# A change to a kernel

A Trainium2 kernel in raw Bass. Each change is traced through the code before it is run; then its result is given, and at the end why.

## The inputs

From the reference program:

~~~python
D_MODEL = 1024
BATCH = 1
SEQ = 512
DEPTH = 2
GLA_HEADS = 4
GLA_DK = D_MODEL // 2 // GLA_HEADS
GLA_DV = D_MODEL // GLA_HEADS
GLA_GATE_RANK = 16
GLA_TAU = 16.0
GLA_CHUNK = 64
SWA_HEADS = 16
SWA_KV_HEADS = 2
SWA_HD = 64
WINDOW = 128
SWA_BLOCK = 128
N_BUCKETS = 32
MAX_DISTANCE = 128
PEER_HEADS = 8
PEER_NKEYS = 128
PEER_NEXPERTS = PEER_NKEYS * PEER_NKEYS
PEER_QDIM = 256
PEER_TOPK = 16
PEER_TOKEN_BLOCK = 128
EPS = 1e-6
GLA_QK_W = GLA_HEADS * GLA_DK
GLA_V_W = GLA_HEADS * GLA_DV
SWA_Q_W = SWA_HEADS * SWA_HD
SWA_KV_W = SWA_KV_HEADS * SWA_HD
SPLIT_SIZES = (GLA_QK_W, GLA_QK_W, GLA_V_W, GLA_GATE_RANK, GLA_V_W, SWA_Q_W, SWA_KV_W, SWA_KV_W, D_MODEL, D_MODEL)
IN_W = GLA_QK_W * 2 + GLA_V_W * 2 + GLA_GATE_RANK + SWA_Q_W + SWA_KV_W * 2 + D_MODEL * 2
kernel_name = 'hybrid_gla_swa_peer_block'
_drawn_inputs = setup_inputs
def setup_inputs(seed: int = 0) -> dict:
    key = jax.random.key(seed)
    ks = jax.random.split(key, 21)
    f32 = jnp.float32
    nrm = lambda k, shape, s: jax.random.normal(k, shape, f32) * s
    L, D = DEPTH, D_MODEL
    return {
        'x': nrm(ks[0], (BATCH, SEQ, D), 1.0),
        'c': nrm(ks[1], (BATCH, D), 1.0),
        'w_ada': nrm(ks[2], (L, D, 6 * D), 0.5 * D ** -0.5),
        'b_ada': nrm(ks[3], (L, 6 * D), 0.02),
        'norm1_g': 1.0 + nrm(ks[4], (L, D), 0.02),
        'w_in': nrm(ks[5], (L, D, IN_W), D ** -0.5),
        'gla_gate_w2': nrm(ks[6], (L, GLA_GATE_RANK, GLA_QK_W), GLA_GATE_RANK ** -0.5),
        'gla_gate_b': nrm(ks[7], (L, GLA_QK_W), 0.1),
        'gla_norm_g': 1.0 + nrm(ks[8], (L, GLA_DV), 0.02),
        'swa_qnorm_g': 1.0 + nrm(ks[9], (L, SWA_HD), 0.02),
        'swa_knorm_g': 1.0 + nrm(ks[10], (L, SWA_HD), 0.02),
        'swa_sinks': nrm(ks[11], (L, SWA_HEADS), 0.5),
        'rel_bias': nrm(ks[12], (N_BUCKETS, SWA_HEADS), 0.2),
        'w_up_a': nrm(ks[13], (L, GLA_V_W, D), GLA_V_W ** -0.5),
        'w_up_b': nrm(ks[14], (L, SWA_Q_W, D), SWA_Q_W ** -0.5),
        'w_out': nrm(ks[15], (L, D, D), D ** -0.5),
        'norm2_g': 1.0 + nrm(ks[16], (L, D), 0.02),
        'peer_wq': nrm(ks[17], (L, D, PEER_HEADS * PEER_QDIM), D ** -0.5),
        'peer_subkeys': nrm(ks[18], (L, 2, PEER_NKEYS, PEER_QDIM // 2), (PEER_QDIM // 2) ** -0.5),
        'peer_u': nrm(ks[19], (L, PEER_NEXPERTS, D), D ** -0.5),
        'peer_v': nrm(ks[20], (L, PEER_NEXPERTS, D), 1.0),
    }
def setup_inputs(seed=0):
    import zlib
    import numpy as np
    out = dict(_drawn_inputs(seed))
    spreads = {}
    factors = {'gla_norm_g': 3.495, 'swa_qnorm_g': 7.51, 'swa_knorm_g': 6.515, 'swa_sinks': 53.692}
    for name, (base, spread) in spreads.items():
        noise = np.random.default_rng([zlib.crc32(name.encode()), seed]).standard_normal(out[name].shape)
        drawn = base * np.exp(spread * noise) if base else spread * noise
        out[name] = __import__('jax').numpy.asarray(drawn.astype(out[name].dtype))
    for name, factor in factors.items():
        out[name] = (out[name] * factor).astype(out[name].dtype)
    return out
~~~

## The kernel

This version passes the check below. Parts that the changes do not touch are left out, as marked.

~~~python
from contextlib import ExitStack
import numpy as np
import concourse.bass as bass
from concourse import mybir
ALU = mybir.AluOpType
ACT = mybir.ActivationFunctionType
F32 = mybir.dt.float32
F32R = mybir.dt.float32r
U32 = mybir.dt.uint32
AX_X = mybir.AxisListType.X
P = 128
DEPTH, SEQ, D = 2, 512, 1024
TT = SEQ // P
KC = D // P
GH, DK, DV, CHUNK = 4, 128, 256, 64
SH, HD = 16, 64
EPS = 1e-6
NEG = -1.0e30
LOWEST = -3.0e38
# ... lines 20 to 26 stand in the diff
U_VE = U_U + NK
N_SPLIT = U_VE + NK
N_ADA1 = 2 * KC
N_ADA2 = N_ADA - N_ADA1
RAW = 4
ORDER_OF = []
for _l in range(DEPTH):
# ... lines 34 to 36 left out
    for _m in range(U_MIXB + 2, U_OUT + 2, 2):
        _o += [("w", _m), ("w", _m + 1)]
        if _l < DEPTH - 1:
            _o += [("a", _m - U_MIXB - 2), ("a", _m - U_MIXB - 1)]
    _o += [("w", m) for m in range(U_OUT + 2, U_WQ + 2)]
# ... lines 42 to 47 stand in the diff
ORDER = {m: n for n, (m, _) in enumerate(COLUMN_UNITS)}
DONE = {}
for _m, _e in COLUMN_UNITS:
    DONE[_m] = (_e, sum(1 for k, e in COLUMN_UNITS if e == _e and k <= _m))
# ... lines 52 to 57 stand in the diff
    i = np.arange(P)
    c[:, C_IDENT:C_IDENT + P] = np.eye(P)
    c[:, C_IOTA:C_IOTA + P] = i[None, :]
    c[:, C_SCAN:C_SCAN + SEQ] = (np.arange(SEQ) % CHUNK != 0)[None, :]
    same = i[:, None] // CHUNK == i[None, :] // CHUNK
# ... lines 63 to 68 stand in the diff
    dist = 255 - np.arange(384)
    return np.broadcast_to(np.where((dist >= 0) & (dist < 128), 0.0, NEG), (P, 384)).astype(np.float32)
def bucket_onehot():
    dist = 255 - np.arange(384)
# ... lines 73 to 80 left out
class Chain:
    def __init__(self, eng, sem):
        self.eng, self.sem, self.n, self.off = eng, sem, 0, 0
    def __call__(self, ins):
        self.n += 1
        ins.then_inc(self.sem, 1)
        self.eng.wait_ge(self.sem, self.off + self.n)
    def enter(self, i, per):
        self.saved, self.per = self.n, per
        self.off, self.n = i * per + self.saved, 0
    def leave(self, count):
        assert self.n == self.per, self.n
        self.off, self.n = 0, self.saved + count * self.per
# ... lines 94 to 101 stand in the diff
    x = at("x", 0, [P, TT, D])
    raw = at("raw", 16, [P, RAW, 1024])
# ... lines 104 to 107 left out
    const = at("const", 80, [P, N_CONST])
    grow = at("grow", 84.5, [P, 2, D])
# ... lines 110 to 113 left out
    Z = 94.875
# ... lines 115 to 147 left out
    part = at("part", Z + 8, [P, 2, SEQ])
# ... lines 149 to 161 left out
    best = at("best", Z + 68, [P, TT, PH, TOPK])
# ... lines 163 to 165 left out
    picked = at("picked", Z + 73, [P, 3, PICKS])
    gden = at("gden", Z + 74.5, [P, 16])
    match = at("match", Z + 76, [P, PH * TOPK, TOPK])
    pair_s = at("pair_s", Z + 84, [P, TT, 2, P])
# ... lines 170 to 187 stand in the diff
    band = at("band", 48, [P, SH, 384])
    ident = const[:, C_IDENT:C_IDENT + P]
    iota = const[:, C_IOTA:C_IOTA + P]
    with ExitStack() as ctx:
        ps = ctx.enter_context(nc.psum_tensor("ps", [P, 8, 512], F32))
        def sem(name):
            return ctx.enter_context(nc.semaphore(name))
        raw_loaded = [sem(f"raw_loaded{b}") for b in range(RAW)]
        ada_used, hi_ready, lo_ready, unit_used = sem("ada_used"), sem("hi_ready"), sem("lo_ready"), sem("unit_used")
        c_loaded, ada_first_loaded = sem("c_loaded"), [sem(f"ada_first_loaded{b}") for b in range(4)]
        col_act, col_dve, row_done = sem("col_act"), sem("col_dve"), sem("row_done")
# ... lines 199 to 207 left out
        x_ready, root_mm, spread_ready = sem("x_ready"), sem("root_mm"), sem("spread_ready")
        gate_mm, soft, decay, decay_exp, keys_ready, tail_mm, tail_ready = (
            sem("gate_mm"), sem("soft"), sem("decay"), sem("decay_exp"),
            sem("keys_ready"), sem("tail_mm"), sem("tail_ready"))
        attn_mm, attn_ready, upd_mm, state_ready, o_mm, o_sq, o_ms, o_rstd, o_done = (
            sem("attn_mm"), sem("attn_ready"), sem("upd_mm"), sem("state_ready"), sem("o_mm"), sem("o_sq"),
            sem("o_ms"), sem("o_rstd"), sem("o_done"))
        tr_mm, tr_hi, tr_done = sem("tr_mm"), sem("tr_hi"), sem("tr_done")
        sq_ready, sq_mm, sq_inv, sq_root, sqk_ready, vs_mm, vs_ready = (
            sem("sq_ready"), sem("sq_mm"), sem("sq_inv"), sem("sq_root"), sem("sqk_ready"), sem("vs_mm"), sem("vs_ready"))
        logit_mm, logit_ready, prob_ready, pT_mm, pT_ready, os_mm, os_ready = (
            sem("logit_mm"), sem("logit_ready"), sem("prob_ready"), sem("pT_mm"), sem("pT_ready"), sem("os_mm"),
            sem("os_ready"))
# ... lines 221 to 239 stand in the diff
        def _(sp):
            def load(place, b):
# ... lines 242 to 260 stand in the diff
            sp.dma_start(mask_s[:], mask_in).then_inc(consts_loaded, 16)
            sp.dma_start(const[:], const_in).then_inc(consts_loaded, 16)
            sp.dma_start(cols[:], cols_in).then_inc(consts_loaded, 16)
            sp.dma_start(x[:], x_in).then_inc(x_loaded, 16)
            for n in range(N_ADA1):
                if n == 12:
                    for h in range(SH):
# ... lines 268 to 275 stand in the diff
                sp.dma_start(rows[:], rows_in[l]).then_inc(params_loaded, 16)
                load_listed(l, 0, RAW)
                if l == 0:
                    sp.wait_ge(band_stored, 16 * SH)
                sp.dma_start(w2[:], w2_in[l]).then_inc(w2_loaded, 16)
# ... lines 281 to 290 left out
                for h in range(SH - 4):
                    load_listed(l, at_head, at_head + 3)
                    at_head += 3
                    sp.wait_ge(bias_free, l * 13 + h + 2)
                    load_bias(h + 4)
                queries = PLACE[l]["w", U_WQ + RAW] - START[l]
                load_listed(l, at_head, queries)
                sp.wait_ge(h_ready, (2 * l + 2) * KC)
                sp.dma_start(sub_raw[:], sub_in[l]).then_inc(sub_loaded, 16)
                load_listed(l, queries, queries + RAW)
# ... lines 301 to 341 stand in the diff
            sp.wait_ge(out_stored, 16 * TT)
        @block.scalar
        def _(act):
            step = Chain(act, act_step)
            def copy(o, i):
                return act.activation(o, i, ACT.Copy)
            def split_at(l, m, r, s, b):
                act.wait_ge(raw_loaded[b], (r + 1) * 16)
# ... lines 350 to 357 stand in the diff
                act.wait_ge(unit_used, used(l, m))
# ... lines 359 to 365 left out
                elif m in (U_V + 3, U_V + 7):
                    dh = (m - U_V) // 4
                    copy(v_g[:, :, dh * 512:dh * 512 + 512], ps[:, 4:8, :]).then_inc(row_done, 1)
                elif m in (U_R + 3, U_R + 7):
                    dh = (m - U_R) // 4
# ... lines 371 to 425 left out
            def transposed_hi(dst, count):
                for c in range(KC):
                    act.wait_ge(tr_mm, count + c + 1)
# ... lines 429 to 435 stand in the diff
            for l in range(DEPTH):
# ... lines 437 to 521 left out
                for m in range(U_WQ, U_U):
                    n = m - U_WQ
                    act.wait_ge(unit_used, used(l, m))
# ... lines 525 to 527 left out
                    copy(q_hi[:, n % 2, :], ps[:, ORDER[m] % 2, :]).then_inc(qhi_ready, 1)
# ... lines 529 to 545 stand in the diff
                for tt in range(TT):
                    def gate_exp(b):
                        if b == 1:
# ... lines 549 to 596 stand in the diff
                s = b % 2 if s is None else s
# ... lines 598 to 626 stand in the diff
                o = ps[0:width, bank, :]
                for c in range(KC):
# ... lines 629 to 633 left out
                    mm = pe.matmul(o, w_hi[:, s, w], mov_lo[:, c, :], start=False, stop=c == KC - 1)
                mm.then_inc(unit_used, 1)
            def row_unit(q, bank0, s, sta_hi, sta_lo):
                for kk in range(2):
                    w = slice(kk * 512, kk * 512 + 512)
                    for tt in range(TT):
                        t = slice(tt * P, tt * P + P)
                        first, last = q == 0 and kk == 0, q == 3 and kk == 1
                        o = ps[:, bank0 + tt, :]
                        pe.matmul(o, sta_hi[:, 2 * q + kk, t], w_hi[:, s, w], start=first, stop=False)
                        pe.matmul(o, sta_hi[:, 2 * q + kk, t], w_lo[:, s, w], start=False, stop=False)
# ... lines 645 to 651 stand in the diff
                    if eng == "act":
                        pe.wait_ge(col_act, l * ACT_DONE + count)
# ... lines 654 to 656 left out
            def unit(l, m):
                if m in ORDER:
# ... lines 659 to 668 left out
                            ready = dict(arriving=tr_done, before=l * 2 * KC + KC)
# ... lines 670 to 676 stand in the diff
            def norm(k):
                for c in range(KC):
# ... lines 679 to 682 left out
                    for tt in range(TT):
                        mm = pe.transpose(ps[:, 4 + c % 4, tt * P:(tt + 1) * P], xn[:, tt, c * P:(c + 1) * P], ident)
                    mm.then_inc(xT_mm, 1)
            def transposed(src, count):
                for c in range(KC):
                    if c >= 4:
                        pe.wait_ge(tr_done, count + c - 3)
                    for tt in range(TT):
# ... lines 691 to 697 stand in the diff
                    pe.wait_ge(band_out, h - 1)
                pe.matmul(ps[:, h % 2, 0:384], rel[:, h:h + 1].to_broadcast([32, P]), onehot[:], start=True, stop=True
                          ).then_inc(band_mm, 1)
            for l in range(DEPTH):
# ... lines 702 to 704 left out
                pe.wait_ge(w2_loaded, (l + 1) * 16)
                pe.wait_ge(col_act, l * ACT_DONE + DONE[U_LR][1])
                def gate(h):
# ... lines 708 to 833 left out
                for m in range(U_MIXB + 1, U_OUT):
                    unit(l, m)
                    if m == U_MIXB + 1:
                        pe.wait_ge(diag_ready, l + 1)
                        for j in range(16):
                            mm = pe.matmul(ps[:, 4 + j // 4, j % 4 * P:j % 4 * P + P], const[:, C_ONES:C_ONES + P],
                                           diag[:, j, :], start=True, stop=True)
# ... lines 841 to 847 stand in the diff
                        pe.wait_ge(row_dve, l + 1)
                    row_unit(q, 4, m % 2, h_hi, h_lo)
                norm(2 * l + 1)
                def score(n):
# ... lines 852 to 857 left out
                    for tt in range(TT):
# ... lines 859 to 862 left out
                        mm = pe.matmul(o, q_lo[:, n % 2, t], sub_hi[:, k], start=False, stop=True)
                    mm.then_inc(score_mm, 1)
# ... lines 865 to 868 left out
                score(15)
# ... lines 870 to 921 stand in the diff
            tt_op = dve.tensor_tensor
            def settle(ins):
                step(ins)
                dve.sem_inc(fence, 1)
            def norm(k, before_scale=None):
# ... lines 927 to 936 left out
                for c in range(0, KC + 2, 2):
                    if c < KC:
# ... lines 939 to 941 left out
                        dve.tensor_scalar(hf[:, c % 4, :], ps[:, 4 + c % 4, :], mod[:, scale0 + c:scale0 + c + 1],
                                          mod[:, shift0 + c:shift0 + c + 1], ALU.mult, ALU.add).then_inc(hf_ready, 1)
# ... lines 944 to 946 left out
            def norm_lo(k, c):
                dve.wait_ge(hhi_ready, k * KC + c + 1)
                tt_op(h_lo[:, c, :], hf[:, c % 4, :], h_hi[:, c, :].bitcast(F32), ALU.subtract).then_inc(h_ready, 1)
            def transposed_lo(dst, hi, count):
# ... lines 951 to 957 stand in the diff
                tt_op(band[:, h, :], ps[:, h % 2, 0:384], mask_s[:], ALU.add).then_inc(band_out, 1)
            def modulation_unit(w, row, n):
                dve.tensor_tensor_reduce(w, w, row[:], 1.0, 0.0, ALU.mult, ALU.add, accum_out=mod[:, n:n + 1]
                                         ).then_inc(ada_used, 1)
            def streamed_modulation(l, n):
                place = PLACE[l]["a", n]
                dve.wait_ge(raw_loaded[place % RAW], 16 * (place // RAW + 1))
                modulation_unit(raw[:, place % RAW, :], silu_row, n)
            def first_modulation():
                dve.wait_ge(silu_ready, 1)
                for n in range(N_ADA1):
# ... lines 969 to 1000 left out
            for l in range(DEPTH):
# ... lines 1002 to 1174 left out
                with dve.Fori(0, PH) as i:
# ... lines 1176 to 1178 left out
                    for tt in range(TT):
                        ins = tt_op(cand[:, tt, :].rearrange("p (a b) -> p a b", a=TOPK),
                                    s1[:, tt, :].unsqueeze(2).to_broadcast([P, TOPK, TOPK]),
                                    s2[:, tt, :].unsqueeze(1).to_broadcast([P, TOPK, TOPK]), ALU.add)
                    settle(ins)
                    top16(lambda j: cand[:, j, :], lambda j: rest[:, j, :], lambda j: pair_t[:, j, 0, :],
                          lambda j: pair_i[:, j, 0, :], TT)
# ... lines 1186 to 1196 stand in the diff
                        if b == 0:
# ... lines 1198 to 1205 stand in the diff
                            if side == 0:
                                step(dve.tensor_scalar(half_i[:], src, 4, None, ALU.logical_shift_right))
# ... lines 1208 to 1210 left out
                            step(tt_op(match[:], iota16, half_f[:].unsqueeze(2).to_broadcast([P, PICKS, TOPK]),
                                       ALU.is_equal))
# ... lines 1213 to 1293 stand in the diff
_INS = ["stream", "x", "c", "cols", "rows", "w2", "sub", "rel", "onehot", "mask", "const"]
def lay_out(x, c, w_ada, b_ada, norm1_g, w_in, gla_gate_w2, gla_gate_b, gla_norm_g, swa_qnorm_g, swa_knorm_g,
# ... lines 1296 to 1305 left out
    stream = np.empty((N_ADA1 + START[DEPTH], P, 1024), f)
# ... lines 1307 to 1309 left out
    row = np.empty((DEPTH, P, DV + SH), f)
    at = np.cumsum([0, 512, 512, 1024, 16, 1024, 1024, 128, 128, 1024, 1024])
# ... lines 1312 to 1316 left out
        for gate, up in ((ga, w_up_a[l]), (gb, w_up_b[l])):
            units.append(np.stack([columns(gate), columns(up)], 1).reshape(2 * KC, P, 1024))
        units += [rows(w_out[l]), columns(peer_wq[l])]
        split = np.concatenate(units)
        for (kind, k), place in PLACE[l].items():
# ... lines 1322 to 1331 left out
        row[l] = np.concatenate([gla_norm_g[l], swa_sinks[l]])[None, :]
# ... lines 1333 to 1352 left out
~~~

## The check

Each version is built for the chip and then run in the instruction-level simulator with its race detector on. The run must end, and the outputs must be finite and agree with the reference within bounds. A version can fail by a data race, a semaphore race, a deadlock, NaN or inf, wrong values, a read of memory that it has not written, or a refusal by the build. The simulator fills memory that was never written with NaN and refuses most reads of bytes that still belong to an earlier tile.

## Change 1, to the kernel above

~~~diff
--- before.py
+++ after.py
@@ -20,7 +20,7 @@
 GLA_TAU = 16.0
 PH, NK, TOPK = 8, 128, 16
 PICKS = PH * TOPK
-GT = 64
+VB = 6
 N_ADA = 6 * KC
 U_Q, U_K, U_LR, U_V, U_R, U_SQ, U_SK, U_SV, U_MIXA, U_MIXB = 0, 4, 8, 9, 17, 25, 33, 35, 36, 52
 U_OUT, U_WQ, U_U = 68, 76, 92
@@ -42,6 +42,7 @@
     ORDER_OF.append(_o + [("w", m) for m in range(U_WQ + 2, N_SPLIT)])
 START = [sum(len(o) for o in ORDER_OF[:_l]) for _l in range(DEPTH + 1)]
 PLACE = [{u: START[_l] + p for p, u in enumerate(ORDER_OF[_l])} for _l in range(DEPTH)]
+SLOT = [{u: p - NK * _l for u, p in PLACE[_l].items()} for _l in range(DEPTH)]
 COLUMN_UNITS = ([(m, "act") for m in range(U_Q, U_V)] + [(m, "act") for m in range(U_SQ, U_MIXA)]
                 + [(m, "act" if m % 2 == 0 else "dve") for m in range(U_MIXA, U_OUT)]
                 + [(m, "dve") for m in range(U_WQ, U_U)] + [(m, "act") for m in range(U_U, U_VE)])
@@ -52,6 +53,7 @@
 ACT_DONE = sum(1 for _, e in COLUMN_UNITS if e == "act")
 DVE_DONE = sum(1 for _, e in COLUMN_UNITS if e == "dve")
 C_IDENT, C_IOTA, C_SCAN, C_CAUSAL, C_HEADS, C_ONES, N_CONST = 0, 128, 256, 768, 896, 1024, 1152
+C_TOKEN = C_HEADS + 64
 V_N1, V_N2, V_BADA, V_GB, V_QN, V_KN, N_COLS = 0, 8, 16, 64, 68, 69, 70
 def constants():
     c = np.zeros((P, N_CONST), np.float32)
@@ -63,6 +65,7 @@
     c[:, C_CAUSAL:C_CAUSAL + P] = same & (i[:, None] <= i[None, :])
     c[:, C_HEADS + 18] = (i < HD) / HD
     c[:, C_HEADS + 19] = (i >= HD) / HD
+    c[:, C_TOKEN:C_TOKEN + TT] = i[:, None] + P * np.arange(TT)[None, :]
     c[:, C_ONES:C_ONES + P] = 1.0
     return c
 def band_mask():
@@ -94,8 +97,9 @@
 def trunk(nc, stream, x_in, c_in, cols_in, rows_in, w2_in, sub_in, rel_in, onehot_in, mask_in, const_in,
           out):
     band_d = nc.dram_tensor("band_bias", (SH, P * 384), F32, kind="Internal").ap()
-    act_d = nc.dram_tensor("expert_act", (NK, P, SEQ), F32, kind="Internal").ap()
-    gate_d = nc.dram_tensor("expert_gate", (SEQ // GT, P, NK, GT), F32, kind="Internal").ap()
+    act_d = nc.dram_tensor("expert_act", (NK * P * SEQ, 1), F32, kind="Internal").ap()
+    act_units = act_d.rearrange("(i j t) o -> i j (t o)", i=NK, j=P)
+    down_d = [nc.dram_tensor(f"expert_down{l}", (NK * P, D), F32, kind="Internal").ap() for l in range(DEPTH)]
     base = (nc.sbuf_base + 31) // 32 * 32
     def at(name, kb, shape, dt=F32):
         return nc.alloc_sbuf_tensor_at(name, shape, dt, offset=base + int(kb * 1024))
@@ -170,18 +174,13 @@
     pair_t = at("pair_t", Z + 88, [P, TT, 2, TOPK])
     pair_i = at("pair_i", Z + 88.5, [P, TT, 2, TOPK], U32)
     pair_r = at("pair_r", Z + 89, [P, TT, 2, P])
-    g_round = at("g_round", Z + 14, [P, TT, P], F32R)
-    idxT = at("idxT", Z + 100, [P, TT, 4, P])
-    gatebuf = at("gatebuf", Z + 36, [P, 2, NK, GT])
-    hot_j = at("hot_j", Z + 0, [P, 2, 4, P], F32R)
-    hot_i = at("hot_i", Z + 4, [P, 2, 4, 2, P], F32R)
-    pick = at("pick", Z + 12, [P, 4, P])
-    same_i = at("same_i", Z + 108, [P, 2, 4, P])
-    y = at("y", Z + 0, [P, TT, D])
-    g_hi = at("g_hi", Z + 16, [P, 2, 8, SEQ], F32R)
-    g_lo = at("g_lo", Z + 48, [P, 2, 8, SEQ], F32R)
-    a_in = at("a_in", Z + 80, [P, 4, 2, SEQ])
-    g_in = at("g_in", Z + 96, [P, 4, SEQ // GT, 2, GT])
+    e_act = at("e_act", Z + 100, [P, TT, PICKS], U32)
+    e_row = at("e_row", Z + 102, [P, TT, PICKS], U32)
+    gate = at("gate", Z + 104, [P, TT, PICKS])
+    acts = at("acts", Z + 106, [P, TT, PICKS])
+    e_id = at("e_id", Z + 75, [P, PICKS])
+    down = [at(f"down{b}", Z + 4 * b, [P, D]) for b in range(VB)]
+    y = at("y", Z + 24, [P, 2, D])
     rel = at("rel", Z + 96, [32, SH])
     onehot = at("onehot", Z + 96.5, [32, 384])
     mask_s = at("mask_s", Z + 98, [P, 384])
@@ -221,19 +220,16 @@
         mixed_sum, mixed_hi, mixed_ready, row_dve = sem("mixed_sum"), sem("mixed_hi"), sem("mixed_ready"), sem("row_dve")
         sub_loaded, subhi_ready, sub_ready, qhi_ready, score_mm, score_ready = (
             sem("sub_loaded"), sem("subhi_ready"), sem("sub_ready"), sem("qhi_ready"), sem("score_mm"), sem("score_ready"))
-        gexp_in, gexp, picked_ready, pick_mm, ghi_ready, idx_ready = (
-            sem("gexp_in"), sem("gexp"), sem("picked_ready"), sem("pick_mm"), sem("ghi_ready"), sem("idx_ready"))
-        hot_ready, hot_used, gate_ready, gate_stored = (sem("hot_ready"), sem("hot_used"), sem("gate_ready"),
-                                                        [sem("gate_stored0"), sem("gate_stored1")])
+        gexp_in, gexp, index_ready, gate_ready = sem("gexp_in"), sem("gexp"), sem("index_ready"), sem("gate_ready")
         gel_stored = [sem("gel_stored0"), sem("gel_stored1")]
-        ag_loaded, w_prod, w_hi_ready, w_ready = ([sem(f"ag_loaded{b}") for b in range(4)], sem("w_prod"),
-                                                  sem("w_hi_ready"), sem("w_ready"))
-        y_done, out_ready, out_stored = sem("y_done"), sem("out_ready"), sem("out_stored")
+        down_stored, acts_got, down_used = sem("down_stored"), sem("acts_got"), sem("down_used")
+        down_got = [sem(f"down_got{b}") for b in range(VB)]
+        out_ready, out_stored = sem("out_ready"), sem("out_stored")
         act_step, dve_step, fence = sem("act_step"), sem("dve_step"), sem("fence")
-        y_zero, same_ready, w2_loaded = sem("y_zero"), sem("same_ready"), sem("w2_loaded")
+        w2_loaded = sem("w2_loaded")
         block = ctx.enter_context(nc.Block())
         def used(l, m):
-            return l * N_SPLIT + m + 3
+            return l * U_VE + m + 3
         def ada_count(l, n):
             return N_ADA1 + l * N_ADA + (n - N_ADA1 if n >= N_ADA1 else N_ADA2 + n) + 1
         @block.sync
@@ -242,19 +238,27 @@
                 sp.dma_start(raw[:, b, :], stream[bass.ds(place, 1)].rearrange("o p f -> p (o f)")
                              ).then_inc(raw_loaded[b], 16)
             def load_split(l, m, b):
-                sp.wait_ge(lo_ready, m + (l * N_SPLIT - RAW + 1))
+                sp.wait_ge(lo_ready, m + (l * U_VE - RAW + 1))
                 load(m + (PLACE[l]["w", 0 + U_U] - U_U + N_ADA1), b)
             def load_listed(l, first, last):
                 for p in range(first, last):
-                    place = START[l] + p
-                    if place >= RAW:
-                        l0 = l if p >= RAW else l - 1
-                        kind, k = ORDER_OF[l0][p - RAW]
+                    n = SLOT[l][ORDER_OF[l][p]]
+                    if n >= RAW:
+                        l0, p0 = (l, p - RAW) if p >= RAW else (l - 1, len(ORDER_OF[l - 1]) - NK + p - RAW)
+                        kind, k = ORDER_OF[l0][p0]
                         if kind == "w":
-                            sp.wait_ge(lo_ready, l0 * N_SPLIT + k + 1)
+                            sp.wait_ge(lo_ready, l0 * U_VE + k + 1)
                         else:
                             sp.wait_ge(ada_used, ada_count(l0, k))
-                    load(N_ADA1 + place, place % RAW)
+                    load(N_ADA1 + START[l] + p, n % RAW)
+                    if p >= RAW and 0 <= p - RAW < NK:
+                        copy_down(l, p - RAW)
+            def copy_down(l, n):
+                unit = stream[N_ADA1 + PLACE[l]["w", U_VE] + n].rearrange("p (k c) -> p k c", k=2)
+                g, dh, q = n // 8, n // 4 % 2, n % 4
+                e = g * 1024 + q * 256
+                sp.dma_start(down_d[l][e:e + 256, dh * 512:dh * 512 + 512].rearrange("(k p) c -> p k c", k=2), unit
+                             ).then_inc(down_stored, 16)
             sp.dma_start(silu_first[:], c_in).then_inc(c_loaded, 16)
             sp.dma_start(rel[:], rel_in).then_inc(consts_loaded, 16)
             sp.dma_start(onehot[:], onehot_in).then_inc(consts_loaded, 16)
@@ -268,8 +272,6 @@
                         sp.wait_ge(band_out, h + 1)
                         sp.dma_start(band_d[h].rearrange("(p c) -> p c", p=P), band[:, h, :]).then_inc(band_stored, 16)
                 sp.dma_start(ada_first[:, n, :], stream[n]).then_inc(ada_first_loaded[n // 4], 16)
-            for half in range(2):
-                sp.sem_inc(gate_stored[half], 16)
             for l in range(DEPTH):
                 if l:
                     sp.wait_ge(small_free, l)
@@ -301,41 +303,8 @@
                 with sp.Fori(U_WQ // RAW + 2, U_VE // RAW - 2) as i:
                     for b in range(RAW):
                         load_split(l, i * RAW + b, b)
-                def load_pair(pair, b):
-                    src = bass.ds(pair * 2, 2)
-                    sp.dma_start(a_in[:, b], act_d[src].rearrange("i j t -> j i t")).then_inc(ag_loaded[b], 16)
-                    sp.dma_start(g_in[:, b].rearrange("p c i t -> p c (i t)"),
-                                 gate_d[:, :, src].rearrange("c j i t -> j c (i t)")).then_inc(ag_loaded[b], 16)
-                v0 = U_VE
-                for n in range(v0 - 8, v0 - 4):
+                for n in range(U_VE - 8, U_VE):
                     load_split(l, n, n % RAW)
-                for half in range(2):
-                    sp.wait_ge(gate_stored[half], 16 + (l + 1) * TT * 16)
-                sp.wait_ge(y_zero, l + 1)
-                sp.wait_ge(gel_stored[0], 16 * (l * (NK // 2) + 8) + 16)
-                sp.wait_ge(gel_stored[1], 16 * (l * (NK // 2) + 8) + 16)
-                for b in range(4):
-                    load_pair(b, b)
-                    load_split(l, v0 - 4 + b, b)
-                for b in range(RAW):
-                    load_split(l, v0 + b, b)
-                for s in range(2):
-                    sp.wait_ge(gel_stored[s], 16 + (l + 1) * (NK // 2) * 16)
-                for b in range(4):
-                    sp.wait_ge(w_ready, l * (NK // 2) + b + 1)
-                    load_pair(4 + b, b)
-                for b in range(RAW):
-                    load_split(l, v0 + RAW + b, b)
-                with sp.Fori(1, NK // 8 - 1) as g:
-                    for k in range(2):
-                        for b in range(RAW):
-                            load_split(l, g * 8 + (v0 + k * RAW + b), b)
-                        for b in (2 * k, 2 * k + 1):
-                            sp.wait_ge(w_ready, g * 4 + (l * (NK // 2) + b + 1))
-                            load_pair(g * 4 + (4 + b), b)
-                for k in range(2):
-                    for b in range(RAW):
-                        load_split(l, N_SPLIT - 8 + k * RAW + b, b)
             for tt in range(TT):
                 sp.wait_ge(out_ready, tt + 1)
                 sp.dma_start(out[tt * P:(tt + 1) * P, :], x[:, tt, :]).then_inc(out_stored, 16)
@@ -350,8 +319,8 @@
                 act.wait_ge(unit_used, used(l, m) - 2)
                 copy(w_hi[:, s, :], raw[:, b, :]).then_inc(hi_ready, 1)
             def split_next(l, m):
-                place = PLACE[l]["w", m]
-                split_at(l, m, place // RAW, m % 2, place % RAW)
+                n = SLOT[l]["w", m]
+                split_at(l, m, n // RAW, m % 2, n % RAW)
             def column_out(l, m, dst, func=ACT.Copy):
                 act.activation(dst, ps[0:dst.shape[0], ORDER[m] % 2, :], func).then_inc(col_act, 1)
             def after_unit(l, m):
@@ -429,7 +398,6 @@
                     copy(dst[:, c, :], ps[:, 4 + c % 4, :]).then_inc(tr_hi, 1)
             act.sem_inc(gel_stored[0], 16)
             act.sem_inc(gel_stored[1], 16)
-            act.sem_inc(gate_ready, 2)
             act.wait_ge(consts_loaded, 80)
             act.wait_ge(c_loaded, 16)
             act.activation(silu_first[:], silu_first[:], ACT.Silu).then_inc(silu_ready, 1)
@@ -529,17 +497,19 @@
                     if n:
                         keep_scores(n - 1)
                 keep_scores(15)
-                def experts(i, n, first, extra=None):
+                def experts(i, n, first, extra=None, ahead=4):
                     for b in range(4):
                         mm = i * n + (U_U + first + b)
                         act.wait_ge(unit_used, used(l, mm))
-                        split_at(l, mm + 2, i * (n // RAW) + (PLACE[l]["w", U_U] + first + b + 2) // RAW, b % 2, (b + 2) % RAW)
+                        if b < ahead:
+                            split_at(l, mm + 2, i * (n // RAW) + (SLOT[l]["w", U_U] + first + b + 2) // RAW, b % 2,
+                                     (b + 2) % RAW)
                         act.wait_ge(gel_stored[b % 2], i * (n * 8) + 16 * (l * NK + first + b - b % 2) // 2 + 16)
                         act.activation(gel[:, b % 2, :], ps[:, b % 2, :], ACT.Gelu_apprx_tanh).then_inc(col_act, 1)
                         if extra:
                             extra(b)
                         act.wait_ge(col_act, i * n + (l * ACT_DONE + DONE[U_U][1] + first + b))
-                        act.dma_start(act_d[bass.ds(i * n + (first + b), 1)].rearrange("o j t -> j (o t)"),
+                        act.dma_start(act_units[bass.ds(i * n + (first + b), 1)].rearrange("o j t -> j (o t)"),
                                       gel[:, b % 2, :]).then_inc(gel_stored[b % 2], 16)
                 with act.Fori(0, 9) as i:
                     experts(i, 4, 0)
@@ -549,48 +519,9 @@
                             act.wait_ge(gexp_in, l * TT + tt + 1)
                             act.activation(best[:, tt], best[:, tt], ACT.Exp).then_inc(gexp, 1)
                     experts(0, 4, 36 + 4 * tt, gate_exp)
-                    act.wait_ge(pick_mm, l * TT + tt + 1)
-                    copy(idxT[:, tt, 0:2, :], ps[:, 4, 0:256].rearrange("p (a b) -> p a b", a=2))
-                    copy(g_round[:, tt, :], ps[:, 4, 256:384]).then_inc(ghi_ready, 1)
-                with act.Fori(0, TT) as tt:
-                    def gates(k):
-                        def extra(b):
-                            for g in range(2):
-                                n = (k * 4 + b) * 2 + g
-                                half = n // 16
-                                act.wait_ge(hot_used, tt * 32 + (l * P + n + 1 + 2))
-                                if n % 16 == 0:
-                                    act.wait_ge(gate_stored[half], tt * 16 + (l * TT * 16 + 16))
-                                t = 4 * (n % 16)
-                                copy(gatebuf[:, half, :, t:t + 4],
-                                     ps[:, 4 + n % 2, :].rearrange("p (t i) -> p i t", t=4)).then_inc(gate_ready, 1)
-                                if n % 16 == 15:
-                                    act.wait_ge(gate_ready, tt * 32 + (l * P + n + 1 + 2))
-                                    act.dma_start(gate_d[bass.ds(tt * 2 + half, 1)].rearrange("o j i t -> j (o i t)"),
-                                                  gatebuf[:, half].rearrange("p i t -> p (i t)")
-                                                  ).then_inc(gate_stored[half], 16)
-                        return extra
-                    for k in range(4):
-                        experts(tt, 16, 52 + 4 * k, gates(k))
-                def pair_hi(g, kk, s):
-                    act.wait_ge(w_prod, g * 4 + (l * 64 + kk + 1))
-                    copy(g_hi[:, s, 2 * kk:2 * kk + 2, :], a_in[:, kk]).then_inc(w_hi_ready, 1)
-                def sum_group(g, s, last=False):
-                    for u in range(8):
-                        act.wait_ge(unit_used, g * 8 + used(l, U_VE + u))
-                        if not (last and u > 5):
-                            split_at(l, g * 8 + (U_VE + u + 2), g * 2 + (PLACE[l]["w", U_VE] + u + 2) // RAW, u % 2,
-                                     (u + 2) % RAW)
-                        if u % 2 and not last:
-                            pair_hi(g + 1, u // 2, 1 - s)
-                experts(0, 4, 116)
-                experts(0, 4, 120)
-                experts(0, 4, 124, lambda b: pair_hi(0, b, 0))
-                with act.Fori(0, 7) as i:
-                    sum_group(i * 2, 0)
-                    sum_group(i * 2 + 1, 1)
-                sum_group(14, 0)
-                sum_group(15, 1, last=True)
+                with act.Fori(0, 18) as i:
+                    experts(i, 4, 52)
+                experts(0, 4, 124, ahead=2)
         @block.gpsimd
         def _(pool):
             def split(m, b, s=None):
@@ -598,29 +529,34 @@
                 pool.wait_ge(hi_ready, m + 1)
                 pool.tensor_tensor(w_lo[:, s, :], raw[:, b, :], w_hi[:, s, :].bitcast(F32), ALU.subtract
                                    ).then_inc(lo_ready, 1)
-            def product(l, g, b):
-                pool.wait_ge(ag_loaded[b], g * 32 + (l * 512 + 32))
-                a4 = a_in[:, b].rearrange("p i (c t) -> p c i t", t=GT)
-                pool.tensor_tensor(a4, a4, g_in[:, b], ALU.mult).then_inc(w_prod, 1)
+            def fetch_act(l, tt, k):
+                pool.indirect_dma_start(out=acts[:, tt, k:k + 1], out_offset=None, in_=act_d,
+                                        in_offset=bass.IndirectOffsetOnAxis(ap=e_act[:, tt, k:k + 1], axis=0)
+                                        ).then_inc(acts_got, 16)
+            def fetch_down(l, tt, k):
+                n = tt * PICKS + k
+                if n >= VB:
+                    pool.wait_ge(down_used, l * TT * PICKS + n - VB + 1)
+                pool.indirect_dma_start(out=down[n % VB][:], out_offset=None, in_=down_d[l],
+                                        in_offset=bass.IndirectOffsetOnAxis(ap=e_row[:, tt, k:k + 1], axis=0)
+                                        ).then_inc(down_got[n % VB], 16)
             for l in range(DEPTH):
-                v0 = l * N_SPLIT + U_VE
                 for m in range(U_U):
-                    split(l * N_SPLIT + m, PLACE[l]["w", m] % RAW, m % 2)
-                with pool.Fori(U_U // RAW, U_VE // RAW - 1) as i:
+                    split(l * U_VE + m, SLOT[l]["w", m] % RAW, m % 2)
+                with pool.Fori(U_U // RAW, U_VE // RAW) as i:
                     for b in range(RAW):
-                        split(i * RAW + (l * N_SPLIT + b), b)
-                split(v0 - RAW, 0)
-                for b in range(RAW - 1):
-                    split(v0 - RAW + b + 1, b + 1)
-                    product(l, 0, b)
-                product(l, 0, RAW - 1)
-                with pool.Fori(0, 15) as g:
-                    for u in range(8):
-                        split(g * 8 + (v0 + u), u % RAW)
-                        if u % 2:
-                            product(l, g + 1, u // 2)
-                for u in range(8):
-                    split(v0 + 120 + u, u % RAW)
+                        split(i * RAW + (l * U_VE + b), b)
+                pool.wait_ge(index_ready, (l + 1) * TT)
+                for s in range(2):
+                    pool.wait_ge(gel_stored[s], 16 + (l + 1) * (NK // 2) * 16)
+                for k in range(PICKS):
+                    fetch_act(l, 0, k)
+                pool.wait_ge(down_stored, (l + 1) * NK * 16)
+                for tt in range(TT):
+                    for k in range(PICKS):
+                        fetch_down(l, tt, k)
+                        if tt < TT - 1:
+                            fetch_act(l, tt + 1, k)
         @block.tensor
         def _(pe):
             def column_unit(m, bank, s, mov_hi, mov_lo, width=P, arriving=None, before=0):
@@ -645,7 +581,7 @@
                         mm = pe.matmul(o, sta_lo[:, 2 * q + kk, t], w_hi[:, s, w], start=False, stop=last)
                 mm.then_inc(unit_used, 1)
             def column(l, m, mov_hi, mov_lo, width=P, arriving=None, before=0):
-                pe.wait_ge(lo_ready, l * N_SPLIT + m + 1)
+                pe.wait_ge(lo_ready, l * U_VE + m + 1)
                 n = ORDER[m]
                 if n >= 2:
                     eng, count = DONE[COLUMN_UNITS[n - 2][0]]
@@ -670,7 +606,7 @@
                     column(l, m, *mov, width=16 if m == U_LR else P, **ready)
                 else:
                     j, q = (m - U_V) // 4, (m - U_V) % 4
-                    pe.wait_ge(lo_ready, l * N_SPLIT + m + 1)
+                    pe.wait_ge(lo_ready, l * U_VE + m + 1)
                     if q == 0 and j:
                         pe.wait_ge(row_done, l * 4 + j)
                     row_unit(q, 4, m % 2, h_hi, h_lo)
@@ -691,7 +627,6 @@
                         mm = pe.transpose(ps[:, 4 + c % 4, tt * P:(tt + 1) * P], src[:, tt, c * P:(c + 1) * P], ident)
                     mm.then_inc(tr_mm, 1)
             pe.sem_inc(unit_used, 2)
-            pe.sem_inc(hot_used, 2)
             pe.wait_ge(consts_loaded, 80)
             for h in range(SH):
                 if h >= 2:
@@ -841,7 +776,7 @@
                         mm.then_inc(grow_mm, 1)
                 for m in range(U_OUT, U_WQ):
                     q, j = (m - U_OUT) % 4, (m - U_OUT) // 4
-                    pe.wait_ge(lo_ready, l * N_SPLIT + m + 1)
+                    pe.wait_ge(lo_ready, l * U_VE + m + 1)
                     if j == 0:
                         pe.wait_ge(mixed_ready, l * KC + 2 * q + 2)
                     elif q == 0:
@@ -870,52 +805,14 @@
                 def experts(i, n, first, extra=None):
                     for b in range(4):
                         e = i * n + (first + b)
-                        pe.wait_ge(lo_ready, e + (l * N_SPLIT + U_U + 1))
+                        pe.wait_ge(lo_ready, e + (l * U_VE + U_U + 1))
                         pe.wait_ge(col_act, e + (l * ACT_DONE + DONE[U_U][1] - 2))
                         column_unit(None, b % 2, b % 2, h_hi, h_lo)
                         if extra:
                             extra(b)
-                with pe.Fori(0, 9) as i:
+                with pe.Fori(0, 32) as i:
                     experts(i, 4, 0)
-                for tt in range(TT):
-                    experts(0, 4, 36 + 4 * tt)
-                    pe.wait_ge(picked_ready, l * TT + tt + 1)
-                    if tt:
-                        pe.wait_ge(idx_ready, l * TT + tt)
-                    for r in range(3):
-                        mm = pe.transpose(ps[:, 4, r * P:(r + 1) * P], picked[:, r, :], ident)
-                    mm.then_inc(pick_mm, 1)
-                pe.wait_ge(idx_ready, (l + 1) * TT)
-                with pe.Fori(0, TT) as tt:
-                    def gates(k):
-                        def extra(b):
-                            for g in range(2):
-                                n = (k * 4 + b) * 2 + g
-                                pe.wait_ge(hot_ready, tt * 32 + (l * P + n + 1))
-                                pe.wait_ge(gate_ready, tt * 32 + (l * P + n + 1))
-                                for q in range(4):
-                                    o = ps[:, 4 + n % 2, q * P:(q + 1) * P]
-                                    pe.matmul(o, hot_j[:, n % 2, q, :], hot_i[:, n % 2, q, 0, :], start=True, stop=False)
-                                    mm = pe.matmul(o, hot_j[:, n % 2, q, :], hot_i[:, n % 2, q, 1, :], start=False,
-                                                   stop=True)
-                                mm.then_inc(hot_used, 1)
-                        return extra
-                    for k in range(4):
-                        experts(tt, 16, 52 + 4 * k, gates(k))
-                for k in range(3):
-                    experts(0, 4, 116 + 4 * k)
                 pe.wait_ge(col_act, (l + 1) * ACT_DONE)
-                def sum_group(g, s):
-                    for u in range(8):
-                        if u < 4:
-                            pe.wait_ge(w_ready, g * 4 + (l * 64 + u + 1))
-                        pe.wait_ge(lo_ready, g * 8 + (l * N_SPLIT + U_VE + u + 1))
-                        if u % 4 == 0:
-                            pe.wait_ge(y_done, g * 2 + (l * 32 + u // 4 + 1))
-                        row_unit(u % 4, u // 4 * 4, u % 2, g_hi[:, s], g_lo[:, s])
-                with pe.Fori(0, 8) as i:
-                    sum_group(i * 2, 0)
-                    sum_group(i * 2 + 1, 1)
         @block.vector
         def _(dve):
             step = Chain(dve, dve_step)
@@ -951,7 +848,6 @@
                 for c in range(KC):
                     dve.wait_ge(tr_hi, count + c + 1)
                     tt_op(dst[:, c, :], ps[:, 4 + c % 4, :], hi[:, c, :].bitcast(F32), ALU.subtract).then_inc(tr_done, 1)
-            dve.sem_inc(y_done, 2)
             dve.wait_ge(consts_loaded, 80)
             for h in range(SH):
                 dve.wait_ge(band_mm, h + 1)
@@ -1186,11 +1082,6 @@
                     dve.tensor_copy(best[:, :, bass.ds(i, 1), :], pair_t[:, :, 0:1, :])
                     step(dve.tensor_copy(posi[:, :, bass.ds(i, 1), :], pair_i[:, :, 0:1, :]))
                     step.leave(PH)
-                def pick_rows(tt):
-                    dve.wait_ge(ghi_ready, l * TT + tt + 1)
-                    dve.tensor_copy(idxT[:, tt, 2, :], g_round[:, tt, :].bitcast(F32))
-                    tt_op(idxT[:, tt, 3, :], ps[:, 4, 256:384], g_round[:, tt, :].bitcast(F32), ALU.subtract
-                          ).then_inc(idx_ready, 1)
                 iota16 = const[:, C_IOTA:C_IOTA + TOPK].unsqueeze(1).to_broadcast([P, PICKS, TOPK])
                 for tt in range(TT):
                     for b in range(4):
@@ -1198,8 +1089,6 @@
                             step(dve.tensor_copy(gden[:, 8:16], best[:, tt, :, 0]))
                             tt_op(best[:, tt], best[:, tt], gden[:, 8:16].unsqueeze(2).to_broadcast([P, PH, TOPK]),
                                   ALU.subtract).then_inc(gexp_in, 1)
-                            if tt:
-                                pick_rows(tt - 1)
                         elif b < 3:
                             side = b - 1
                             src = posi[:, tt].rearrange("p h k -> p (h k)")
@@ -1213,81 +1102,48 @@
                             m4 = match[:].rearrange("p (h k) a -> p h k a", h=PH)
                             t4 = topf[:, tt].rearrange("p (h s) a -> p h s a", s=2)[:, :, side, :]
                             step(tt_op(m4, m4, t4.unsqueeze(2).to_broadcast([P, PH, TOPK, TOPK]), ALU.mult))
-                            if tt and side == 0:
-                                dve.wait_ge(pick_mm, l * TT + tt)
                             step(dve.tensor_reduce(picked[:, side, :], match[:], AX_X, ALU.add))
                         else:
+                            step(dve.scalar_tensor_tensor(out=e_id[:], in0=picked[:, 0, :], scalar=float(NK),
+                                                          in1=picked[:, 1, :], op0=ALU.mult, op1=ALU.add))
+                            dve.tensor_copy(e_row[:, tt, :], e_id[:])
+                            step(dve.tensor_scalar(e_act[:, tt, :], e_id[:], float(SEQ),
+                                                   const[:, C_TOKEN + tt:C_TOKEN + tt + 1], ALU.mult, ALU.add))
+                            dve.sem_inc(index_ready, 1)
                             dve.wait_ge(gexp, l * TT + tt + 1)
-                            if tt:
-                                dve.wait_ge(picked_ready, l * TT + tt)
                             step(dve.tensor_reduce(gden[:, 0:8], best[:, tt], AX_X, ALU.add))
                             step(dve.reciprocal(gden[:, 0:8], gden[:, 0:8]))
-                            tt_op(picked[:, 2, :].rearrange("p (h k) -> p h k", h=PH), best[:, tt],
-                                  gden[:, 0:8].unsqueeze(2).to_broadcast([P, PH, TOPK]), ALU.mult
-                                  ).then_inc(picked_ready, 1)
-                pick_rows(TT - 1)
-                dve.wait_ge(idx_ready, (l + 1) * TT)
-                iota4 = iota.unsqueeze(1).to_broadcast([P, 4, P])
-                with dve.Fori(0, TT) as tt:
-                    step.enter(tt, 1)
-                    step(dve.tensor_copy(pick[:], idxT[:, bass.ds(tt, 1)].rearrange("p o a b -> p (o a) b")))
-                    def row(n, r):
-                        return pick[:, r, 4 * n:4 * n + 4].unsqueeze(2).to_broadcast([P, 4, P])
-                    def match_i(n):
-                        tt_op(same_i[:, n % 2], iota4, row(n, 0), ALU.is_equal).then_inc(same_ready, 1)
-                    match_i(0)
-                    for n in range(32):
-                        dve.wait_ge(hot_used, tt * 32 + (l * P + n + 1))
-                        tt_op(hot_j[:, n % 2], iota4, row(n, 1), ALU.is_equal)
-                        if n < 31:
-                            if n:
-                                dve.wait_ge(hot_ready, tt * 32 + (l * P + n))
-                            match_i(n + 1)
-                        dve.wait_ge(same_ready, tt * 32 + (l * P + n + 1))
-                        tt_op(hot_i[:, n % 2, :, 0, :], same_i[:, n % 2], row(n, 2), ALU.mult)
-                        tt_op(hot_i[:, n % 2, :, 1, :], same_i[:, n % 2], row(n, 3), ALU.mult).then_inc(hot_ready, 1)
-                    dve.wait_ge(hot_ready, tt * 32 + (l * P + 32))
-                step.leave(TT)
-                dve.wait_ge(hot_used, (l + 1) * P + 2)
-                dve.memset(y[:], 0.0).then_inc(y_zero, 1)
-                dve.wait_ge(y_zero, l + 1)
-                def pair_lo(g, kk, s):
-                    dve.wait_ge(w_hi_ready, g * 4 + (l * 64 + kk + 1))
-                    tt_op(g_lo[:, s, 2 * kk:2 * kk + 2, :], a_in[:, kk], g_hi[:, s, 2 * kk:2 * kk + 2, :].bitcast(F32),
-                          ALU.subtract).then_inc(w_ready, 1)
-                def add_sums(g, dh):
-                    dve.wait_ge(unit_used, g * 8 + (used(l, U_VE) + 4 * dh + 3))
-                    dve.wait_ge(y_done, g * 2 + (l * 32 + dh + 1))
-                    w = slice(dh * 512, dh * 512 + 512)
-                    tt_op(y[:, :, w], y[:, :, w], ps[:, 4 * dh:4 * dh + 4, :], ALU.add).then_inc(y_done, 1)
-                def sum_group(g, s, first=False, last=False):
-                    for u in range(8):
-                        if u == 0 and not first:
-                            add_sums(g - 1, 1)
-                        if u == 4:
-                            add_sums(g, 0)
-                            if last:
-                                dve.wait_ge(y_done, (l + 1) * 32 + 1)
-                                step(tt_op(y[:, :, 0:512], y[:, :, 0:512],
-                                           grow[:, 1, 0:512].unsqueeze(1).to_broadcast([P, TT, 512]), ALU.mult))
-                                step(tt_op(x[:, :, 0:512], x[:, :, 0:512], y[:, :, 0:512], ALU.add))
-                        if u % 2 and not last:
-                            pair_lo(g + 1, u // 2, 1 - s)
-                for kk in range(4):
-                    pair_lo(0, kk, 0)
-                sum_group(0, 0, first=True)
-                sum_group(1, 1)
-                with dve.Fori(1, 7) as i:
-                    sum_group(i * 2, 0)
-                    sum_group(i * 2 + 1, 1)
-                sum_group(14, 0)
-                sum_group(15, 1, last=True)
-                add_sums(15, 1)
-                dve.wait_ge(y_done, (l + 1) * 32 + 2)
+                            step(tt_op(gate[:, tt, :].rearrange("p (h k) -> p h k", h=PH), best[:, tt],
+                                       gden[:, 0:8].unsqueeze(2).to_broadcast([P, PH, TOPK]), ALU.mult))
+                def landed(l, n):
+                    return l * len(range(n % VB, TT * PICKS, VB)) + n // VB + 1
+                def total(tt, part):
+                    return ps[:, 2 * part:2 * part + 2, :].rearrange("p a b -> p (a b)") if tt < 2 else y[:, part, :]
+                dve.wait_ge(col_act, (l + 1) * ACT_DONE)
                 for tt in range(TT):
-                    step(tt_op(y[:, tt, 512:], y[:, tt, 512:], grow[:, 1, 512:], ALU.mult))
-                    tt_op(x[:, tt, 512:], x[:, tt, 512:], y[:, tt, 512:], ALU.add
-                          ).then_inc(x_ready if l < DEPTH - 1 else out_ready, 1)
+                    n0 = l * TT * PICKS + tt * PICKS
+                    dve.wait_ge(acts_got, 16 * (n0 + PICKS))
+                    step(tt_op(gate[:, tt, :], gate[:, tt, :], acts[:, tt, :], ALU.mult))
+                    for k in range(PICKS):
+                        b = (tt * PICKS + k) % VB
+                        row, w = down[b][:], gate[:, tt, k:k + 1]
+                        dve.wait_ge(down_got[b], 16 * landed(l, tt * PICKS + k))
+                        o = total(tt, k % 2)
+                        if k < 2:
+                            dve.tensor_scalar(o, row, w, None, ALU.mult).then_inc(down_used, 1)
+                        else:
+                            dve.wait_ge(down_used, n0 + k - 1)
+                            dve.scalar_tensor_tensor(out=o, in0=row, scalar=w, in1=o, op0=ALU.mult, op1=ALU.add
+                                                     ).then_inc(down_used, 1)
+                    dve.wait_ge(down_used, n0 + PICKS)
+                    if tt < 2:
+                        step(dve.tensor_copy(y[:, 0, :], total(tt, 0)))
+                        step(tt_op(y[:, 0, :], y[:, 0, :], total(tt, 1), ALU.add))
+                    else:
+                        step(tt_op(y[:, 0, :], y[:, 0, :], y[:, 1, :], ALU.add))
+                    step(tt_op(y[:, 0, :], y[:, 0, :], grow[:, 1, :], ALU.mult))
+                    step(tt_op(x[:, tt, :], x[:, tt, :], y[:, 0, :], ALU.add))
+                    dve.sem_inc(x_ready if l < DEPTH - 1 else out_ready, 1)
                 if l < DEPTH - 1:
                     dve.wait_ge(x_ready, (2 * l + 2) * TT)
                     dve.sem_inc(small_free, 1)
~~~

### Trace

1. The diff, hunk by hunk.
 - Constants: `VB = 6` replaces `GT`; `SLOT` is PLACE less 128 per layer; `C_TOKEN = 960`, four columns.
 - DRAM: flat `act_d`, and `down_d[l]`.
 - SBUF: `e_act`, `e_row`, `gate`, `acts` at Z+100 to Z+108; `e_id` at Z+75; `down` at Z+0 to Z+24; `y` at Z+24 to Z+32.
 - Semaphores: `index_ready`, `down_stored`, `acts_got`, `down_used`, `down_got[6]`; `used` counts by U_VE.
 - SP: `load_listed` calls `copy_down`; the V loads into `raw` go.
 - ACT, Pool, PE: gate matrices, products and sum groups go; Pool gathers instead.
 - DVE: expert indices, a weighted sum in PSUM banks 0 to 3 for tt 0 and 1 or in `y` for tt 2 and 3, and the residual.

2. Constants and slots. U_U = 92, so U_VE = 220 and N_SPLIT = 348. Layer 0 has 348 split units plus its modulation units. `SLOT` removes 128 per layer, a multiple of RAW = 4, so the buffer index stays aligned. At layer 1 with p = 0, p0 = len - 128 - 4 names unit 216, and the wait is `lo_ready` >= 217. Pool issues 220 splits per layer, so the value is reached. Layer 0 experts end with `ahead=2`, so the split of unit 219 is the last, and PE waits for 220. These counts agree.

3. Index arithmetic. `e_id = picked0 * 128 + picked1`, at most 16383. `e_act = e_id * 512 + token` is at most 8,388,607, below 2^24, hence exact in fp32. `act_d` is laid out as (i*128 + j)*512 + t, which matches. For `down_d`, unit n has g = n//8, dh = n//4%2, q = n%4, and rows e + k*128 + p. The old `row_unit` used the same q and kk order, so the layout matches. Columns 960 to 963 are written by `constants` and clear of the printed columns 914 and 915.

4. Memory. `acts` ends at Z+108 = 202.875 KiB from the base, below the old `same_i` end at Z+112. `down` and `y` occupy Z+0 to Z+32, which the old hot, y and g_hi buffers used. `fetch_down` follows `gel_stored` complete, so the PE expert columns have finished. The neighbours of `e_id` at Z+75 to Z+75.5 are partly in omitted lines; the printed `gden` ends at Z+74.5625 and `match` starts at Z+76.

5. Vector accumulation. k = 0 and 1 write parts 0 and 1. k = 2 waits `down_used` >= n0 + 1, which is the completion of k = 0. k = 127 waits n0 + 126, completion of k = 125. `scalar_tensor_tensor` has one PSUM tensor (`o`) and one SBUF tensor, which satisfies the one-PSUM-input rule of the Trainium skill's PSUM page. Before the first write DVE waits for `col_act` at the full layer count, so banks 0 and 1 have been read by ACT. Buffer reuse: n = 6 waits `down_used` >= 1, n = 511 waits 506. `landed(0, 6)` is 2, the second landing in buffer 0. Each down buffer has its own semaphore, and the next gather to it waits for consumption. This part holds.

6. Activation gathers. Can `acts_got` reach 2048 before all of tt = 0 landed? Pool issues 128 `fetch_act(0, k)`, then `fetch_down(0, 0)`, `fetch_act(1, 0)`, up to `fetch_act(1, 5)`; the first `down_used` wait is at n = 6. No instruction waits for the first 128 to land. So up to 134 gathers may share the count when DVE waits for 2048. The Trainium skill's DMA page says that two DMAs in flight on one semaphore can satisfy such a wait too early. This is a possible semaphore race, whose detection depends on how completions within the Pool queue are treated.

7. V copies. Pool waits `down_stored` >= (l + 1) * 2048. `copy_down` is called only from `load_listed`, when 0 <= p - 4 < 128, so p must run from 4 through 131. How far does `load_listed` go? The last call ends at `queries + RAW`, with `queries` the position of ("w", 80). Afterwards SP uses `load_split`, starting at unit 84, which makes no copies.

8. Position of unit 80. Eighty split units precede it, along with all modulation units of the layer, since the tail of ORDER_OF from U_OUT + 2 is split units only. N_ADA = 48, N_ADA1 = 16, N_ADA2 = 32. `ada_count(l, n)` gives a layer its own units 16 to 47 first, then the next layer's 0 to 15. The printed loop, m = 54, 56, ..., 68, adds those next 16 only `if _l < DEPTH - 1`.
 - Layer 0: 80 + 32 + 16 = 128, so p ends at 131 and there are exactly 128 copies.
 - Layer 1: 80 + 32 = 112, so p ends at 115 and the copies are n = 0 to 111, only 112.
 Lines 34 to 36 are omitted, but `ada_count` and the need for 48 modulation columns per layer fix the 32.

9. Consequence. After layer 0, `down_stored` = 2048. After all layer 1 copies it is 2048 + 112*16 = 3840. Pool waits for 4096 before the first `fetch_down(1, 0, 0)`. No other line increments `down_stored`. The activation gathers of tt = 0 land, then DVE waits on `down_got[0]`, and SP waits on `out_ready` >= 1. All remain blocked. Layer 1 cannot borrow other increments, since the count falls short even when every copy finishes.

10. Remaining places. Layer 1 copies start after `small_free`, incremented after `x_ready`, so they cannot satisfy the layer 0 wait. The removed `y_zero`, `gate_stored` and `hot_used` initial increments go together with their printed waits.

11. Weighing. Two faults stand: the shared `acts_got` count, which needs a particular completion order or a strict detector and would appear in layer 0, and the missing 16 copies of layer 1, which stall Pool on every schedule. The certain one ranks first: the forecast is a hang in layer 1 with `down_stored` at 3840 against 4096, with the semaphore race as the main alternative.

Verdict before the run: it deadlocks (chance of passing: 4 in 100).

### Result

The version failed with a semaphore race.

~~~text
SemaphoreRace: DVE (I-19463) waits for semaphore $193 acts_got >= 2048, which can be met by Pool (I-3839) (incremented it to 16), Pool (I-3842) (incremented it to 32), Pool (I-3845) (incremented it to 48), Pool (I-3848) (incremented it to 64), Pool (I-3851) (incremented it to 80), Pool (I-3854) (incremented it to 96), Pool (I-3857) (incremented it to 112), Pool (I-3860) (incremented it to 128), Pool (I-3863) (incremented it to 144), Pool (I-3866) (incremented it to 160), Pool (I-3869) (incremented it to 176), Pool (I-3872) (incremented it to 192), Pool (I-3875) (incremented it to 208), Pool (I-3878) (incremented it to 224), Pool (I-3881) (incremented it to 240), Pool (I-3884) (incremented it to 256), Pool (I-3887) (incremented it to 272), Pool (I-3890) (incremented it to 288), Pool (I-3893) (incremented it to 304), Pool (I-3896) (incremented it to 320), Pool (I-3899) (incremented it to 3
~~~

## Trying a fix

Step 6 found it: 134 gathers share `acts_got` before Pool's first `down_used` wait, so DVE's 2048 can count `fetch_act(1, k)`; the message is cut. Gathers need alternating counts. Step 9's 16 missing copies and `streamed_modulation`'s stale `PLACE` count, 32 rounds high in layer 1, also need mending.

~~~diff
--- before.py
+++ after.py
@@ -223,5 +223,6 @@
         gexp_in, gexp, index_ready, gate_ready = sem("gexp_in"), sem("gexp"), sem("index_ready"), sem("gate_ready")
         gel_stored = [sem("gel_stored0"), sem("gel_stored1")]
-        down_stored, acts_got, down_used = sem("down_stored"), sem("acts_got"), sem("down_used")
+        down_stored, down_used = sem("down_stored"), sem("down_used")
+        acts_got = [sem(f"acts_got{b}") for b in range(2)]
         down_got = [sem(f"down_got{b}") for b in range(VB)]
         out_ready, out_stored = sem("out_ready"), sem("out_stored")
@@ -301,4 +302,6 @@
                 sp.dma_start(sub_raw[:], sub_in[l]).then_inc(sub_loaded, 16)
                 load_listed(l, queries, queries + RAW)
+                for n in range(queries, NK):
+                    copy_down(l, n)
                 with sp.Fori(U_WQ // RAW + 2, U_VE // RAW - 2) as i:
                     for b in range(RAW):
@@ -533,5 +536,5 @@
                 pool.indirect_dma_start(out=acts[:, tt, k:k + 1], out_offset=None, in_=act_d,
                                         in_offset=bass.IndirectOffsetOnAxis(ap=e_act[:, tt, k:k + 1], axis=0)
-                                        ).then_inc(acts_got, 16)
+                                        ).then_inc(acts_got[tt % 2], 16)
             def fetch_down(l, tt, k):
                 n = tt * PICKS + k
@@ -857,5 +860,5 @@
                                          ).then_inc(ada_used, 1)
             def streamed_modulation(l, n):
-                place = PLACE[l]["a", n]
+                place = SLOT[l]["a", n]
                 dve.wait_ge(raw_loaded[place % RAW], 16 * (place // RAW + 1))
                 modulation_unit(raw[:, place % RAW, :], silu_row, n)
@@ -1123,5 +1126,5 @@
                 for tt in range(TT):
                     n0 = l * TT * PICKS + tt * PICKS
-                    dve.wait_ge(acts_got, 16 * (n0 + PICKS))
+                    dve.wait_ge(acts_got[tt % 2], 16 * PICKS * (l * (TT // 2) + tt // 2 + 1))
                     step(tt_op(gate[:, tt, :], gate[:, tt, :], acts[:, tt, :], ALU.mult))
                     for k in range(PICKS):
~~~

Token block tt + 2 reuses a semaphore only after `fetch_down(tt + 1, 0)` waits for `down_used` from block tt, which follows DVE's wait. Layer 1 then likely makes copies 112 to 127, reaching 4096, and its modulation waits match the loads into `raw`. One semaphore is added while the change freed many. The remaining risk is a stale count or a memory overlap in left-out lines; a pass is likelier than not. Chance of passing: 77 in 100.

The patched version failed with a data race.

~~~text
PsumBankConflict: PSUM bank conflict (core 0): DVE WRITE(ps) and the earlier Activation WRITE(ps) both use PSUM bank 2, partitions 0-31, and nothing orders them: the earlier instruction is Activation instruction #801 and engine DVE is only synchronized with Activation instructions through #799. Two engines may not access one 2048-byte PSUM bank within the same 32-partition quadrant at the same time, reads included and whether or not their bytes overlap (here partitions 0-127 on Activation and 0-127 on DVE): the bank is one single-ported RAM per partition and the hardware does not arbitrate. On trn2 the NEFF runs to completion and NRT reports TRAINIUM_NC_ERROR_TYPE_PSUM_COLLISION (NRT_EXEC_COMPLETED_WITH_ERR, code 1004), a colliding read can return corrupted data and a colliding Activation or DVE write is mostly dropped; measured for every pairing of a PE write, an Activation read or write and a DVE read or write in one block, clean across quadrants and across banks. Order the two with a semaphore wait, or put them on different banks. (neuron-cc's scheduler fences such pairs, in a pas
~~~

### A second try, on top of the first

The first race is gone; a fault it hid now shows. In a message cut at its end, DVE writes PSUM bank 2 after Activation #801 did, while DVE is synchronized only through #799. DVE's `col_act` wait covers the last gelu; likely #799 is that gelu, #800 its store and #801 layer 1's first norm pass, which likely squares `x[:, 0, :]` into bank 2 once `x_ready` rises. DVE raises it after token block 0, then writes `total(1, 1)`, banks 2 and 3. The change's `tt < 2` keeps block 1 in PSUM too. A repair must end DVE's PSUM sums before the first `x_ready`. Moving block 1 to `y`, as blocks 2 and 3 already do, needs no knowledge of the banks in left-out lines.

~~~diff
--- before.py
+++ after.py
@@ -1122,5 +1122,5 @@
                     return l * len(range(n % VB, TT * PICKS, VB)) + n // VB + 1
                 def total(tt, part):
-                    return ps[:, 2 * part:2 * part + 2, :].rearrange("p a b -> p (a b)") if tt < 2 else y[:, part, :]
+                    return ps[:, 2 * part:2 * part + 2, :].rearrange("p a b -> p (a b)") if tt < 1 else y[:, part, :]
                 dve.wait_ge(col_act, (l + 1) * ACT_DONE)
                 for tt in range(TT):
@@ -1140,5 +1140,5 @@
                                                      ).then_inc(down_used, 1)
                     dve.wait_ge(down_used, n0 + PICKS)
-                    if tt < 2:
+                    if tt < 1:
                         step(dve.tensor_copy(y[:, 0, :], total(tt, 0)))
                         step(tt_op(y[:, 0, :], y[:, 0, :], total(tt, 1), ALU.add))
~~~

Block 0's PSUM reads finish before its `x_ready` increment, so a norm pass behind that increment cannot meet them. Block 1 takes the `y` path of blocks 2 and 3; the step waits order its writes after block 0's reads, and no memory or count is added. Layer 1 has probably not run beyond its start, so its added copies and corrected modulation waits are untested. A pass is likelier than not. Chance of passing: 77 in 100.

The patched version passed the check.

The pass confirms that the five hunks of the first try and the move of block 1 suffice together; none was tested alone, and the patched version was not run on a chip. The patch cures the races and keeps block `tt + 1`'s gathers in flight. It gives up PSUM sums for block 1. Two sentences of the tries were too strong. "Gathers need alternating counts" names one remedy, and a Pool wait for the current block's 128 gathers to land, placed before each next block's gathers, would also order the later increments. "A repair must end DVE's PSUM sums" leaves out the different banks that the message allows. The first try's remaining risk also left out a PSUM bank conflict. That the norm pass writes bank 2 after `x_ready` was a guess at left-out lines, which the pass fits without proving.

## Why change 1 failed

Step 6 cites the first rule: two DMAs in flight sharing a semaphore can pass a wait early. Before the change, `load_pair` reused a buffer's `ag_loaded[b]` only after `w_ready`, so the next loads could not feed an earlier wait. A chip would be at risk too: DVE could multiply `gate` by stale `acts`.

The second rule is in the Trainium skill's PSUM page: two engines must not touch one bank in the same quadrant at the same time, whichever bytes they use. A `col_act` wait orders only Activation work up to that count, and each `x_ready` increment may release later work. The old code finished every read of `ps` in `add_sums` and waited for `y_done` before its residual loop first raised `x_ready` for the next layer. The change raises it inside the token loop, with block 1's PSUM sums still to come.

The trace in hindsight. Step 6 found the race with the right number, 134. Step 11 then put it below a hang in layer 1, although the wait for 2048 stands in layer 0 and DVE meets it first on every run; step 6 also left open "how completions within the Pool queue are treated", which the cited page answers only for the chip.

Step 5's "This part holds" is false. It checked banks 0 and 1 against Activation's earlier reads, but not block 1's sums against what block 0's `x_ready` releases, and the second run stopped on a conflict in bank 2, likely that one. Step 11's "Two faults stand" is therefore too few.

Steps 7 and 8 counted correctly, as far as the printed lines show: layer 1 makes 112 copies. The patched version adds `for n in range(queries, NK)`, the missing 16. The hang was not run.

The account of it in steps 9 and 11 is false, because an earlier stall went unseen. Step 2 closed the slots without visiting `place = PLACE[l]["a", n]` in `streamed_modulation`. In layer 1 that asks each `raw_loaded` for 32 rounds more than `SLOT` supplies, while SP waits on `ada_used` before reusing the slot. DVE would hang there, before any layer 1 gather (not run; the calls stand in left-out lines). The patched version uses `SLOT` there.

Step 10 is false on `y_zero`, which had no initial increment: the `memset` of `y` raised it. The removed initial increment is that of `y_done`, in `dve.sem_inc(y_done, 2)`.

To carry over. When DMAs for the next tile share one counting semaphore with the current ones, check that each of their increments is ordered after the consumer's wait or after the increments that the wait counts. Rank such a race by where its wait is met, ahead of a hang in a later layer. When a ready signal moves into a loop, check what it releases against the PSUM banks that later iterations use.
